# A change to a kernel

A Trainium2 kernel in raw Bass. Each change is traced through the code before it is run; then its result is given, and at the end why.

## The inputs

From the reference program:

~~~python
D_MODEL = 1024
BATCH = 1
SEQ = 256
DEPTH = 2
DEC_BATCH = 8
DEC_SEQ = 1
PAST_LEN = 2048
PAGE_SIZE = 128
N_EVEN = (DEPTH + 1) // 2
N_ODD = DEPTH // 2
MIX_WIDTH = D_MODEL
HG_HEADS = 4
HG_DK = 128
HG_DV = MIX_WIDTH // 2 // HG_HEADS
GLA_HEADS = 4
GLA_DV = MIX_WIDTH // 2 // GLA_HEADS
GLA_DK = GLA_DV // 2
GLA_RANK = 16
GLA_GATE_NORM = 16.0
ML_HEADS = 4
ML_DV = MIX_WIDTH // ML_HEADS
ML_DK = ML_DV // 2
CONV_W = 4
ML_QK = 2 * ML_HEADS * ML_DK
D_FF_DENSE = 2816
D_FF_EXPERT = 3584
N_EXPERTS = 8
TOP_K = 2
CHUNK = 64
EPS = 1e-5
ALPHA = (2.0 * DEPTH) ** 0.25
BETA = (8.0 * DEPTH) ** -0.25
EVEN_WIDTHS = (HG_HEADS * HG_DK, HG_HEADS * HG_DK, HG_HEADS * HG_DV, HG_HEADS * HG_DV,
               GLA_HEADS * GLA_DK, GLA_HEADS * GLA_DK, GLA_HEADS * GLA_DV, GLA_HEADS * GLA_DV,
               GLA_RANK)
EVEN_IN = (2 * HG_HEADS * HG_DK + 2 * HG_HEADS * HG_DV + 2 * GLA_HEADS * GLA_DK
           + 2 * GLA_HEADS * GLA_DV + GLA_RANK)
F32 = jnp.float32
~~~

The reference program's inputs, by name, type and shape:

~~~text
x_prompt: float32 [1, 256, 1024]
x_sample: float32 [8, 1, 1024]
state_hgrn: float32 [1, 8, 4, 128, 128]
state_gla: float32 [1, 8, 4, 64, 128]
state_mlstm_C: float32 [1, 8, 4, 128, 256]
state_mlstm_n: float32 [1, 8, 4, 128]
state_mlstm_m: float32 [1, 8, 4]
state_mlstm_conv: float32 [1, 8, 3, 1024]
w_in_even: float32 [1, 1024, 3600]
hg_lower_bounds: float32 [2, 512]
w_gk: float32 [1, 16, 256]
b_gk: float32 [1, 256]
gn_hg: float32 [1, 128]
gn_gla: float32 [1, 128]
w_out_even: float32 [1, 1024, 1024]
w1_dense: float32 [1, 1024, 2816]
w3_dense: float32 [1, 1024, 2816]
w2_dense: float32 [1, 2816, 1024]
w_in_odd: float32 [1, 1024, 3080]
b_gate_odd: float32 [1, 8]
conv_w: float32 [1, 4, 1024]
conv_b: float32 [1, 1024]
hn_w: float32 [1, 1024]
w_out_odd: float32 [1, 1024, 1024]
w_router: float32 [1, 1024, 8]
w1_moe: float32 [1, 8, 1024, 3584]
w3_moe: float32 [1, 8, 1024, 3584]
w2_moe: float32 [1, 8, 3584, 1024]
ln1_g: float32 [2, 1024]
ln1_b: float32 [2, 1024]
ln2_g: float32 [2, 1024]
ln2_b: float32 [2, 1024]
~~~

## The kernel

This version passes the check below. Parts that the changes do not touch are left out, as marked.

~~~python
import concourse.bass as bass
from concourse import mybir
from contextlib import ExitStack
import numpy as np
F32 = mybir.dt.float32
F32R = mybir.dt.float32r
I32 = mybir.dt.int32
U32 = mybir.dt.uint32
ALU = mybir.AluOpType
ACT = mybir.ActivationFunctionType
AX = mybir.AxisListType
P = 128
D = 1024
KD = D // P
NP_ = 256
NS = 8
N = NP_ + NS
DEPTH = 2
ALPHA = (2.0 * DEPTH) ** 0.25
EPS = 1e-5
CH = 64
# ... lines 22 to 29 left out
FD = 2816 // P
MH = 4
# ... lines 32 to 41 left out
NBLK = FE * P // BLK
GPJ = 3 * FE
NSPLIT = 4
# ... lines 45 to 66 left out
HF, GK, HI, GV, HQ, GQ, HGATE, GGATE = (0, 16, 20, 24, 4, 18, 8, 12)
OUT0_ORDER = [4, 5, 6, 7, 0, 1, 2, 3]
# ... lines 69 to 78 left out
LN_OF = [("ln1g0", "ln1b0"), ("ln2g0", "ln2b0"), ("ln1g1", "ln1b1"), ("ln2g1", "ln2b1")]
# ... lines 80 to 91 left out
def bc(ap, shape):
    return ap.to_broadcast(list(shape))
def decoder_step(nc, A):
    ctx = ExitStack()
    with ctx:
        filled = [SBUF_LOW]
        def sb(name, shape, dt=F32):
            filled[0] += -(-int(np.prod(shape[1:])) * 4 // 32) * 32
            assert filled[0] <= ARENA_AT, (name, filled[0], ARENA_AT)
            return ctx.enter_context(nc.sbuf_tensor(name, shape, dt))
# ... lines 102 to 104 left out
        def sem(name):
            return ctx.enter_context(nc.semaphore(name))
        ring = sb("ring", [P, RING, SLOT])
        con = sb("con", [P, NCON])
        whi, wlo = sb("whi", [P, NSPLIT, D], F32R), sb("wlo", [P, NSPLIT, D], F32R)
        high, low = sb("high", [P, KD * N], F32R), sb("low", [P, KD * N], F32R)
        Xh, Xl = (t[:, :].rearrange("p (k n) -> p k n", k=KD) for t in (high, low))
# ... lines 112 to 116 left out
        wrout = sb("wrout", [P, KD, NE])
        wgk = sb("wgk", [RANK, GPAIR * P])
        bgate = sb("bgate", [MH, 2])
        m0 = sb("m0", [MH, NS])
        X = sb("X", [P, KD, N])
        R = sb("R", [P, KD, N])
        SQ = sb("SQ", [P, KD, N])
# ... lines 124 to 129 stand in the diff
        def con_(n):
            a, b = CON[n]
            return con[:, a:b]
        def vec_(n, i=0, w=1):
            a = VEC[n][0] + i
            return vec[:, a:a + w]
        ident, ones = con_("ident"), con_("ones")
        eps, one = con_("eps"), con_("one")
# ... lines 138 to 154 left out
        S = region(KT * P).rearrange("p (j n) -> p j n", j=KT)
# ... lines 156 to 178 left out
        Xin = [(Xh, Xl), (Yh, Yl)] + [(Xh, Xl)] * 3
# ... lines 180 to 261 left out
        high_ready, low_ready = sem("high_ready"), sem("low_ready")
        xh_ready, xl_ready = sem("xh_ready"), sem("xl_ready")
        x_loaded, small_loaded, scan_mask_loaded = sem("x_loaded"), sem("small_loaded"), sem("scan_mask_loaded")
        state0_loaded, state1_loaded, conv_loaded = sem("state0_loaded"), sem("state1_loaded"), sem("conv_loaded")
        psum_ready = sem("psum_ready")
        bank_free = [sem(f"bank_free{b}") for b in range(8)]
        act_own, dve_own, pool_own = sem("act_own"), sem("dve_own"), sem("pool_own")
# ... lines 269 to 275 left out
        sph_ready, spg_ready, vq_ready = sem("sph_ready"), sem("spg_ready"), sem("vq_ready")
        snew_ready, s_final = sem("snew_ready"), sem("s_final")
# ... lines 278 to 283 stand in the diff
                                                              sem("qk_ready"), sem("og_ready"))
        lgi_ready, lga_ready, lgl_ready, rows_ready, exprow_ready = (sem("lgi_ready"), sem("lga_ready"), sem("lgl_ready"),
# ... lines 286 to 322 left out
        LS = {(n, i): s for s, (n, i, _) in enumerate(loads)}
# ... lines 324 to 350 left out
        J = {n: i for i, n in enumerate(jobs)}
        NJOB = len(jobs)
        assert len(J) == NJOB
        tiles = [(LS[("w_in0", IN0[s - s % 2])], s % 2, ("z", IN0[s])) for s in range(28)]
        tiles += [(LS[("w_out0", i - i % 3)], i % 3, ("mix", 0, i)) for i in range(KD)]
        T13 = len(tiles)
        tiles += [(LS[("w13", f)], i, (n, f)) for f in range(FD) for i, n in enumerate(("h1", "h3"))]
        T2 = len(tiles)
        tiles += [(LS[("w2", f - f % 3)], f % 3, ("w2", f)) for f in range(FD)]
        TIN1 = len(tiles)
        tiles += [(LS[("w_in1", l[0])], m, ("y", i)) for l in IN1_LOADS for m, i in enumerate(l)]
        TOUT1 = len(tiles)
# ... lines 363 to 375 stand in the diff
        def wait_h_free(eng, f):
            if f < KD:
                eng.wait_ge(psum_ready, J[("h3", FD - 1)] + 1)
            else:
                eng.wait_ge(w2_used, f - KD + 1)
        def see(eng, name):
            eng.wait_ge(psum_ready, J[name] + 1)
            return bank[J[name] % 8]
        def freed(name):
            return bank_free[J[name] % 8]
        def wait_taken(eng, name):
            eng.wait_ge(bank_free[J[name] % 8], J[name] // 8 + 1)
# ... lines 388 to 391 left out
        class Own:
            def __init__(self, eng, s):
                self.eng, self.s, self.n = eng, s, 0
            def settle(self, ins):
                ins.then_inc(self.s, 1)
                self.n += 1
                self.eng.wait_ge(self.s, self.n)
            def start(self, ins):
                ins.then_inc(self.s, 1)
                self.n += 1
            def wait(self):
                self.eng.wait_ge(self.s, self.n)
# ... lines 404 to 437 left out
        def _(pe):
            at = [0]
            def job(name):
                assert jobs[at[0]] == name, (jobs[at[0]], name)
                n = at[0]
                at[0] += 1
                if n >= 8:
                    pe.wait_ge(bank_free[n % 8], n // 8)
                return bank[n % 8]
            def done(ins):
                ins.then_inc(psum_ready, 1)
# ... lines 449 to 452 left out
            def split_product(out, xh, xl, wh, wl, start, stop):
                pe.matmul(out, xh, wh, start=start, stop=False)
                pe.matmul(out, xh, wl, start=False, stop=False)
                return pe.matmul(out, xl, wh, start=False, stop=stop)
            def projection(first, last, stage):
                for g in range(first, last):
                    out = job(tiles[g][2])[:, 0:N]
                    pe.wait_ge(low_ready, g + 1)
                    for n, c in enumerate(OUT0_ORDER if stage == 1 else range(KD)):
                        if g == first:
                            pe.wait_ge(xl_ready, KD * stage + n + 1)
                        w = slice(c * P, (c + 1) * P)
                        hi, lo = Xin[stage]
                        mm = split_product(out, whi[:, g % NSPLIT, w], wlo[:, g % NSPLIT, w], hi[:, c, :], lo[:, c, :],
                                           n == 0, n == KD - 1)
                    done(mm)
            def projection_by_inputs(first, last, stage):
                outs = [job(tiles[g][2])[:, 0:N] for g in range(first, last)]
# ... lines 471 to 481 stand in the diff
            pe.wait_ge(x_loaded, 32)
            out = job("gr")[0:RANK, 0:N]
            done(product(out, lambda c: wgr[:, c, :], lambda c: X[:, c, :], KD))
# ... lines 485 to 495 left out
            def turned_values(m):
                last = (HI if m < 2 else GV) + 2 * (m % 2) + 1
                wait_taken(pe, ("z", last))
# ... lines 499 to 509 left out
            def scores(part, pair):
                out = job((part, pair))
                j0, j1 = (0, HG) if part == "sch" else (HG, KT)
                first = heads_of(j0)[0]
                for c in (2 * pair, 2 * pair + 1):
                    lo = CH * (c % 2)
# ... lines 516 to 521 left out
            def updates_h(c):
                lo, a = CH * (c % 2), c // 2
# ... lines 524 to 528 left out
            def updates_g(c):
                lo, a = CH * (c % 2), c // 2
# ... lines 531 to 537 left out
            def outputs(part, c):
                lo, a = CH * (c % 2), c // 2
                j0, j1 = (0, HG) if part == "oh" else (HG, KT)
                first = heads_of(j0)[0]
# ... lines 542 to 657 left out
                square_sum(h)
            projection(24, 25, 0)
# ... lines 660 to 682 stand in the diff
                for j in range(KD):
                    if f == 0:
# ... lines 685 to 696 stand in the diff
                for c in range(KD):
                    for i in range(2):
                        mm = pe.matmul(out[32 * i:32 * i + MH, 0:N], wgate[:, c, i * MH:(i + 1) * MH], X[:, c, :],
                                       start=(c == 0), stop=(c == KD - 1))
                done(mm)
# ... lines 702 to 723 left out
            def key_scores(h):
                pe.wait_ge(qk_ready, max(QK1.index(h), QK1.index(MH + h)) + 1)
# ... lines 726 to 845 left out
            projection(T + 23, T + 24, 3)
# ... lines 847 to 854 stand in the diff
                mm = pe.matmul(out, wrout[:, k, :], X[:, k, :], start=(k == 0), stop=(k == KD - 1))
            done(mm)
# ... lines 857 to 878 left out
            def wait_bank(b):
                pe.wait_ge(bank_free[b], len(range(b, NJOB, 8)))
# ... lines 881 to 915 left out
            def down(j, b, first=0, end=8):
# ... lines 917 to 920 left out
                last = b == NBLK - 1
# ... lines 922 to 975 left out
            more = pe.value_load(nmore[0:1, 0:1], min_val=0, max_val=MAXPASS - 1)
# ... lines 977 to 983 stand in the diff
            A_ = nc.scalar.activation
# ... lines 985 to 991 left out
            def round_input(src, k, to=Xh):
                A_(to[:, k, :], src[:, k, :], ACT.Copy).then_inc(xh_ready, 1)
            def round_tile(g):
                load, part, _ = tiles[g]
                act.wait_ge(slot_loaded[load % RING], 16 * (load // RING + 1))
                if g >= NSPLIT:
                    wait_tile_used(act, g - NSPLIT)
                A_(whi[:, g % NSPLIT, :], ring[:, load % RING, part * D:(part + 1) * D], ACT.Copy).then_inc(high_ready, 1)
# ... lines 1000 to 1121 left out
            for h in range(HG):
                A_(SQ[:, h, :], o0[:, h, :], ACT.Square).then_inc(osq_ready, 1)
# ... lines 1124 to 1129 left out
            for h in range(HG, HV):
                A_(SQ[:, h, :], o0[:, h, :], ACT.Square).then_inc(osq_ready, 1)
# ... lines 1132 to 1140 left out
                act.wait_ge(y_ready, i + 1)
                round_input(gate0, HG + i, Yh)
# ... lines 1143 to 1176 stand in the diff
                own.settle(take(("h1", f), sil[:, f % 2, :], ACT.Silu))
                act.nop().then_inc(freed(("h1", f)), 1)
                act.nop().then_inc(silu_ready, 1)
                round_tile(T13 + 2 * f + NSPLIT)
                round_tile(T13 + 2 * f + 1 + NSPLIT)
            def round_hidden(f):
                act.wait_ge(h_ready, f + 1)
                wait_h_free(act, f)
# ... lines 1185 to 1195 stand in the diff
            act.dma_start(state[:, 0:8192], A["state1"]).then_inc(state1_loaded, 16)
            def tap(i):
                n = QK1.index(i)
                z = see(act, ("y", i))
                if n >= 3:
                    act.wait_ge(qk_ready, n - 2)
                A_(uc[:, n % 3, :], z[:, 0:N], ACT.Identity, scale=vec_("convw3", i), bias=vec_("convb", i)).then_inc(tap_ready, 1)
                A_(tail[:, i, :], z[:, NP_ - 3:NP_], ACT.Copy).then_inc(tap_ready, 1)
                A_(us[:, i, 3, :], z[:, NP_:N], ACT.Copy).then_inc(tap_ready, 1)
            def sigmoid(i):
# ... lines 1206 to 1211 left out
                A_(sg[:, n % 2, :], sg[:, n % 2, :], ACT.Exp, scale=-1.0).then_inc(sg_ready, 1)
            def take_values1(i):
                take(("y", V1 + i), v1[:, i, :], ACT.Copy).then_inc(freed(("y", V1 + i)), 1)
            def take_gate1(i):
# ... lines 1216 to 1218 left out
                A_(og[:, i, :], og[:, i, :], ACT.Exp, scale=-1.0).then_inc(og_ready, 1)
# ... lines 1220 to 1349 left out
            own.wait()
# ... lines 1351 to 1363 left out
            A_(hssq, h1[:, :, NP_:N], ACT.Square).then_inc(hssq_ready, 1)
# ... lines 1365 to 1369 left out
            A_(stds, stds, ACT.Exp, scale=-0.5).then_inc(stds_ready, 1)
            act.wait_ge(psum_ready, J[("y", IN1[23])] + 1)
# ... lines 1372 to 1375 left out
            scaled_states(0)
# ... lines 1377 to 1384 stand in the diff
                if g % 3 == 0:
                    act.wait_ge(slot_loaded[s % RING], 16 * (s // RING + 1) + j * (16 * FE // RING))
                if not first:
                    act.wait_ge(granule_used, j * GPJ + (g + 1))
                A_(whi[:, g % NSPLIT, :], ring[:, s % RING, (g % 3) * D:(g % 3 + 1) * D], ACT.Copy).then_inc(whi_ready, 1)
# ... lines 1390 to 1394 left out
            for t, (t0, n) in enumerate(TT):
# ... lines 1396 to 1401 left out
                if t == 1:
                    act.wait_ge(route1, 1)
                    A_(w12[:, 0, :], w12[:, 0, :], ACT.Exp).then_inc(route2, 1)
# ... lines 1405 to 1412 left out
            def expert(j, last=False):
                nc.scalar.preload_act_table_set("silu_and_others")
                for g in range(AHEAD, GPJ):
                    round_granule(j, g)
                    if g in SILU_AT:
                        b = SILU_AT[g]
                        act.wait_ge(granule_used, j * GPJ + (W13_AT[b] + 8 + NSPLIT))
                        A_(sE, bank[2 * (b % 2)], ACT.Silu).then_inc(silE_ready, 1)
                    if g in TURNED_AT:
                        b = TURNED_AT[g]
                        act.wait_ge(t_psum, j * NBLK + (b + 1))
                        A_(hTh[:, b % 2].rearrange("p f n -> p (f n)"), bank[TURN_BANK], ACT.Copy).then_inc(hTh_ready, 1)
# ... lines 1425 to 1429 left out
                A_(yh[:, 0:BLK], bank[4], ACT.Copy).then_inc(yh_ready, 1)
                act.wait_ge(granule_used, j * GPJ + (GPJ + NSPLIT))
                A_(yh[:, BLK:D], bank[5], ACT.Copy).then_inc(yh_ready, 1)
# ... lines 1433 to 1439 left out
            more = act.value_load(nmore[0:1, 0:1], min_val=0, max_val=MAXPASS - 1)
# ... lines 1441 to 1447 stand in the diff
            V = nc.vector
            def rest_of_input(src, k, stage):
                dve.wait_ge(xh_ready, KD * stage + (OUT0_ORDER.index(k) if stage == 1 else k) + 1)
                hi, lo = Xin[stage]
                V.tensor_tensor(lo[:, k, :], src[:, k, :], hi[:, k, :].bitcast(F32), ALU.subtract).then_inc(xl_ready, 1)
            def rest_of_tiles(first, last):
                for g in range(first, last):
                    load, part, _ = tiles[g]
                    dve.wait_ge(high_ready, g + 1)
                    V.tensor_tensor(wlo[:, g % NSPLIT, :], ring[:, load % RING, part * D:(part + 1) * D],
                                    whi[:, g % NSPLIT, :].bitcast(F32), ALU.subtract).then_inc(low_ready, 1)
# ... lines 1459 to 1462 left out
            V.tensor_tensor(lbt[:, 0, :], vec_("lb0", 0, HG), vec_("lb1", 0, HG), ALU.subtract).then_inc(lb_diff_ready, 1)
            dve.wait_ge(lb_ready, 1)
            V.tensor_scalar(lbt[:, 2, :], lbt[:, 1, :], -1.0, 1.0, ALU.mult, ALU.add).then_inc(lbc_ready, 1)
# ... lines 1466 to 1631 left out
            def sample_state(i):
                b, s0 = i // 3, S0[:, :, i // 3, :]
                if i % 3 == 0:
                    own.start(V.tensor_tensor(Sp[0], vb[:, b], bc(ks[:, :, b:b + 1], [P, KT, P]), ALU.mult))
                elif i % 3 == 1:
                    own.start(V.tensor_tensor(s0, s0, bc(as0[:, :, b:b + 1], [P, KT, P]), ALU.mult))
                else:
# ... lines 1639 to 1688 stand in the diff
                dve.wait_ge(h_ready, f + 1)
                dve.nop().then_inc(freed(("h3", f)), 1)
                rest_of_tiles(T13 + 2 * f + NSPLIT, T13 + 2 * f + NSPLIT + 2)
# ... lines 1692 to 1696 left out
            def rest_of_hidden(f):
                dve.wait_ge(hh_ready, f + 1)
# ... lines 1699 to 1705 stand in the diff
                    for t0, n in TT:
                        V.tensor_scalar(tokens[:, t0:t0 + n], con_("iota")[:, 0:n], float(t0 - N), None, ALU.add).then_inc(token_ready, 1)
                rest_of_tiles(T2 + f + NSPLIT, T2 + f + NSPLIT + 1)
# ... lines 1709 to 1716 stand in the diff
                u, s = see(dve, ("y", i)), uc[:, n % 3, :]
                dve.wait_ge(tap_ready, 3 * n + 3)
                for d in range(1, 4):
                    w = vec_(f"convw{3 - d}", i)
                    own.start(V.scalar_tensor_tensor(out=s[:, d:NP_], in0=u[:, 0:NP_ - d], scalar=w, in1=s[:, d:NP_],
                                                     op0=ALU.mult, op1=ALU.add))
                    own.start(V.scalar_tensor_tensor(out=s[:, NP_:N], in0=us[:, i, 3 - d, :], scalar=w, in1=s[:, NP_:N],
                                                     op0=ALU.mult, op1=ALU.add))
                    own.wait()
# ... lines 1726 to 1731 left out
            def arguments(h):
# ... lines 1733 to 1738 left out
                own.wait()
# ... lines 1740 to 1816 left out
            def centre_samples():
                mean = see(dve, "hms")[:, 0:MH * NS].rearrange("p (h b) -> p h b", h=MH)
# ... lines 1819 to 1829 left out
            def new_sample_state(b, first, n):
                dve.wait_ge(vb1_loaded[b], 16)
                dve.wait_ge(kv_ready, b + 1)
                for h in range(first, first + n):
                    own.start(V.scalar_tensor_tensor(out=Cs[:, h, b, :], in0=vb1[b][:, h * MDV:(h + 1) * MDV],
                                                     scalar=ki[:, h, b:b + 1], in1=Cs[:, h, b, :], op0=ALU.mult, op1=ALU.add))
                if first + n == MH:
                    own.wait()
                    dve.nop().then_inc(cnew_ready, 1)
# ... lines 1839 to 1946 left out
            gated1(3)
# ... lines 1948 to 1955 stand in the diff
                V.tensor_tensor(wlo[:, g % NSPLIT, :], ring[:, s % RING, (g % 3) * D:(g % 3 + 1) * D],
                                whi[:, g % NSPLIT, :].bitcast(F32), ALU.subtract).then_inc(wlo_ready, 1)
# ... lines 1958 to 1960 left out
            for t, (t0, n) in enumerate(TT):
                own.start(V.tensor_scalar(picked[:, t, 0:1], token[:, 0:1], float(t0 - N), None, ALU.add))
            own.wait()
# ... lines 1964 to 1966 left out
            own.wait()
# ... lines 1968 to 1970 left out
            own.wait()
            for t in range(3):
                own.start(V.max_index(idx[:, t, :], mx[:, t, :], L[:, t, :]))
            V.tensor_tensor(w12[:, 0, :], mx[:, :, 1], mx[:, :, 0], ALU.subtract).then_inc(route1, 1)
            own.wait()
# ... lines 1976 to 1979 left out
            own.wait()
# ... lines 1981 to 2050 left out
            def expert(j, last=False):
                slots(j)
                for g in range(AHEAD, GPJ):
# ... lines 2054 to 2059 left out
                    if g in TURNED_AT:
                        b = TURNED_AT[g]
                        dve.wait_ge(hTh_ready, j * NBLK + (b + 1))
                        V.tensor_tensor(hTl[:, b % 2].rearrange("p f n -> p (f n)"), bank[TURN_BANK],
                                        hTh[:, b % 2].bitcast(F32).rearrange("p f n -> p (f n)"),
                                        ALU.subtract).then_inc(hT_ready, 1)
# ... lines 2066 to 2078 left out
                for k in range(KD):
                    dve.wait_ge(sc_psum, j * KD + (k + 1))
                    V.tensor_tensor(R[:, k, :], R[:, k, :], bank[SCATTER_BANK[k]][:, 0:N], ALU.add)\
                     .then_inc(r_ready if last else sc_added, 1)
                    if k % 2 == 1 and not last:
                        rest_of_granule(j, GPJ + NSPLIT + k // 2)
            with dve.Fori(0, more * NE + (NE - 1)) as j:
# ... lines 2086 to 2092 stand in the diff
            Pv = nc.gpsimd
            for j in range(GPAIR):
# ... lines 2095 to 2100 stand in the diff
                .then_inc(zero_stored, 16)
            n = 0
# ... lines 2103 to 2107 left out
            pool.wait_ge(psum_ready, J[("mix", 0, KD - 1)] + 1)
# ... lines 2109 to 2111 left out
            for i in range(2):
                r = slice(GLA_DK * i, GLA_DK * (i + 1))
                for j in range(GPAIR):
                    pool.dma_start(vb[r, :, HG + j, :], bc(wide[:, j, i, :].unsqueeze(0), [GLA_DK, NS, P])).then_inc(vb_loaded, 16)
            pool.wait_ge(snew_ready, NS)
            pool.dma_start(A["o_state0s"], state[:, 0:6144]).then_inc(stored0, 16)
# ... lines 2118 to 2183 left out
def _layout(i):
# ... lines 2185 to 2190 left out
    hq, hf, hi, hg, gq, gk, gv, gg, gr = (w[:, s:e] for s, e in zip(ends[:-1], ends[1:]))
# ... lines 2192 to 2256 left out
~~~

## The check

Each version is built for the chip and then run in the instruction-level simulator with its race detector on. The run must end, and the outputs must be finite and agree with the reference within bounds. A version can fail by a data race, a semaphore race, a deadlock, NaN or inf, wrong values, a read of memory that it has not written, or a refusal by the build. The simulator fills memory that was never written with NaN and refuses most reads of bytes that still belong to an earlier tile.

## Change 1, to the kernel above

~~~diff
--- before.py
+++ after.py
@@ -124,6 +124,7 @@
         state = in_arena("state", [P, STATE], F32, ARENA - STATE)
         arena = in_arena("arena", [P, ARENA], F32, 0)
         nm = sb("nm", [P, N])
+        part = sb("part", [P, P])
         lbt = sb("lbt", [P, 3, HG])
         bank = [ctx.enter_context(nc.psum_tensor(f"bank{b}", [P, 512], F32))[:, :] for b in range(8)]
         spare = lbt[:, 0, 0:1]
@@ -278,6 +279,8 @@
         osq_ready, rms_ready, on_ready, y_ready = sem("osq_ready"), sem("rms_ready"), sem("on_ready"), sem("y_ready")
         r_ready, centred, sq_ready, rstd_ready, scaled, x_ready = (sem("r_ready"), sem("centred"), sem("sq_ready"),
                                                                   sem("rstd_ready"), sem("scaled"), sem("x_ready"))
+        part_ready, shift_ready, based, shifted = sem("part_ready"), sem("shift_ready"), sem("based"), sem("shifted")
+        sqsum_ready, meansq_ready, var_ready = sem("sqsum_ready"), sem("meansq_ready"), sem("var_ready")
         silu_ready, h_ready = sem("silu_ready"), sem("h_ready")
         hh_ready, hl_ready, w2_used = sem("hh_ready"), sem("hl_ready"), sem("w2_used")
         tap_ready, conv_done, sg_ready, qk_ready, og_ready = (sem("tap_ready"), sem("conv_done"), sem("sg_ready"),
@@ -363,13 +366,21 @@
         tiles += [(LS[("w_out1", i - i % 3)], i % 3, ("mix", 2, i)) for i in range(KD)]
         TOUT0, NT = 28, len(tiles)
         last_tile = {load: n for n, (load, _, _) in enumerate(tiles)}
+        SQ_ORDER = [[2, 3, 0, 1, 4, 5, 6, 7], [2, 3, 4, 0, 1, 5, 6, 7], [2, 3, 0, 1, 4, 5, 6, 7]]
+        def squares_at(n, k):
+            return KD * n + SQ_ORDER[n].index(k) + 1
+        def shift_bank(n):
+            return bank[J[("mix", n, 1)] % 8]
+        SCALE_PARTS = [(0, 1), (1, 2), (2, 4), (4, 6), (6, 8)]
+        def scaled_at(n, k):
+            return len(SCALE_PARTS) * n + [i for i, (a, b) in enumerate(SCALE_PARTS) if a <= k < b][0] + 1
         def wait_slot_used(eng, load):
             eng.wait_ge(low_ready, last_tile[load] + 1)
         def wait_tile_used(eng, g):
             name = tiles[g][2]
             if name[0] != "w2":
                 eng.wait_ge(psum_ready, J[name] + 1)
-            elif name[1] < FD - 1:
+            elif name[1] < FD - 2:
                 eng.wait_ge(w2_used, name[1] + 1)
             else:
                 eng.wait_ge(psum_ready, J[("mix", 1, KD - 1)] + 1)
@@ -471,11 +482,14 @@
                 pe.wait_ge(low_ready, last)
                 hi, lo = Xin[stage]
                 for c in range(KD):
+                    w = slice(c * P, (c + 1) * P)
+                    pe.wait_ge(xh_ready, KD * stage + c + 1)
+                    for g, out in zip(range(first, last), outs):
+                        pe.matmul(out, whi[:, g % NSPLIT, w], hi[:, c, :], start=(c == 0), stop=False)
+                        pe.matmul(out, wlo[:, g % NSPLIT, w], hi[:, c, :], start=False, stop=False)
                     pe.wait_ge(xl_ready, KD * stage + c + 1)
-                    w = slice(c * P, (c + 1) * P)
-                    for g in range(first, last):
-                        mm = split_product(outs[g - first], whi[:, g % NSPLIT, w], wlo[:, g % NSPLIT, w], hi[:, c, :], lo[:, c, :],
-                                           c == 0, c == KD - 1)
+                    for g, out in zip(range(first, last), outs):
+                        mm = pe.matmul(out, whi[:, g % NSPLIT, w], lo[:, c, :], start=False, stop=(c == KD - 1))
                         if c == KD - 1:
                             done(mm)
             projection(0, 1, 0)
@@ -660,23 +674,68 @@
             for h in range(HG, HV):
                 square_sum(h)
             projection(25, TOUT0, 0)
-            def layernorm(n):
-                out = job(("mean", n)) if n < 3 else bank[0]
+            def shift_sum(n):
+                pe.wait_ge(part_ready, 1)
+                wait_taken(pe, ("mix", n, 1))
+                for k in range(2):
+                    pe.wait_ge(r_ready, KD * n + k + 1)
+                    mm = pe.matmul(shift_bank(n)[:, 0:N], part[:], R[:, k, :], start=(k == 0), stop=(k == 1))
+                mm.then_inc(shift_ready, 1)
+            def centred_sum(n, k):
+                pe.wait_ge(r_ready, KD * n + k + 1)
+                return pe.matmul(bank[J[("mean", n)] % 8][:, 0:N], ones, R[:, k, :], start=(k == 2), stop=(k == KD - 1))
+            def pair_square_sums(n, stop=False):
+                pe.wait_ge(sqsum_ready, n + 1)
+                for k in range(2):
+                    mm = pe.matmul(bank[J[("var", n)] % 8][:, 0:N], ones, SQ[:, k, :], start=(n != 1 and k == 0), stop=False)
+                return mm
+            def square_sum_of(n, k, start=False, stop=False):
+                pe.wait_ge(sq_ready, squares_at(n, k))
+                return pe.matmul(bank[J[("var", n)] % 8][:, 0:N], ones, SQ[:, k, :], start=start, stop=stop)
+            def open_sums(n):
+                job(("mean", n))
+            def open_square_sums(n):
+                pe.wait_ge(based, 3 * (n + 1))
+                pe.wait_ge(shifted, n + 1)
+                job(("var", n))
+            def out_projection(first, stage, n):
+                projection(first, first + 3, stage)
+                shift_sum(n)
+                projection(first + 3, first + KD - 1, stage)
+                g = first + KD - 1
+                out = job(tiles[g][2])[:, 0:N]
+                open_sums(n)
+                open_square_sums(n)
+                pe.wait_ge(low_ready, g + 1)
+                hi, lo = Xin[stage]
+                for i, c in enumerate(OUT0_ORDER if stage == 1 else range(KD)):
+                    w = slice(c * P, (c + 1) * P)
+                    mm = split_product(out, whi[:, g % NSPLIT, w], wlo[:, g % NSPLIT, w], hi[:, c, :], lo[:, c, :],
+                                       i == 0, i == KD - 1)
+                    if i in (2, 4):
+                        centred_sum(n, i)
+                        centred_sum(n, i + 1)
+                    if i == 6:
+                        centred_sum(n, 6)
+                        pair_square_sums(n)
+                done(mm)
+                square_sum_of(n, 6)
+                done(centred_sum(n, 7))
+                done(square_sum_of(n, 7, stop=True))
+            def layernorm():
                 for k in range(KD):
-                    pe.wait_ge(r_ready, KD * n + k + 1)
-                    mm = pe.matmul(out[:, 0:N], ones, R[:, k, :], start=(k == 0), stop=(k == KD - 1))
+                    pe.wait_ge(r_ready, KD * 3 + k + 1)
+                    mm = pe.matmul(bank[0][:, 0:N], ones, R[:, k, :], start=(k == 0), stop=(k == KD - 1))
                 mm.then_inc(psum_ready, 1)
-                out = job(("var", n)) if n < 3 else bank[1]
                 for k in range(KD):
-                    pe.wait_ge(sq_ready, KD * n + k + 1)
-                    mm = pe.matmul(out[:, 0:N], ones, SQ[:, k, :], start=(k == 0), stop=(k == KD - 1))
+                    pe.wait_ge(sq_ready, KD * 3 + k + 1)
+                    mm = pe.matmul(bank[1][:, 0:N], ones, SQ[:, k, :], start=(k == 0), stop=(k == KD - 1))
                 mm.then_inc(psum_ready, 1)
-            projection(TOUT0, T13, 1)
-            layernorm(0)
+            out_projection(TOUT0, 1, 0)
             projection_by_inputs(T13, T13 + 3, 2)
             projection(T13 + 3, T2, 2)
             outs = []
-            for f in range(FD):
+            for f in range(FD - 2):
                 g = T2 + f
                 pe.wait_ge(low_ready, g + 1)
                 pe.wait_ge(hl_ready, f + 1)
@@ -685,12 +744,34 @@
                         outs.append(job(("mix", 1, j))[:, 0:N])
                     w = slice(j * P, (j + 1) * P)
                     mm = split_product(outs[j], whi[:, g % NSPLIT, w], wlo[:, g % NSPLIT, w], Xh[:, f % KD, :], Xl[:, f % KD, :],
-                                       f == 0, f == FD - 1)
-                    if f == FD - 1:
-                        done(mm)
-                if f < FD - 1:
-                    mm.then_inc(w2_used, 1)
-            layernorm(1)
+                                       f == 0, False)
+                mm.then_inc(w2_used, 1)
+            pe.wait_ge(low_ready, T2 + FD)
+            pe.wait_ge(hl_ready, FD)
+            for j in range(KD):
+                w = slice(j * P, (j + 1) * P)
+                for f in range(FD - 2, FD):
+                    g = T2 + f
+                    mm = split_product(outs[j], whi[:, g % NSPLIT, w], wlo[:, g % NSPLIT, w], Xh[:, f % KD, :], Xl[:, f % KD, :],
+                                       False, f == FD - 1)
+                done(mm)
+                if j == 2:
+                    shift_sum(1)
+                if j == 5:
+                    open_sums(1)
+                    centred_sum(1, 2)
+                    centred_sum(1, 3)
+                if j == 6:
+                    centred_sum(1, 4)
+            centred_sum(1, 5)
+            open_square_sums(1)
+            square_sum_of(1, 4, start=True)
+            square_sum_of(1, 5)
+            centred_sum(1, 6)
+            square_sum_of(1, 6)
+            done(centred_sum(1, 7))
+            pair_square_sums(1)
+            done(square_sum_of(1, 7, stop=True))
             def gate_logits():
                 pe.wait_ge(x_ready, 2 * KD)
                 out = job("gg")
@@ -847,8 +928,7 @@
             head_square(3)
             pe.wait_ge(hssq_ready, 1)
             sample_mean("hvs", hssq)
-            projection(TOUT1, NT, 4)
-            layernorm(2)
+            out_projection(TOUT1, 4, 2)
             out = job("lgT")[0:NE, 0:N]
             for k in range(KD):
                 pe.wait_ge(x_ready, 2 * KD + k + 1)
@@ -977,7 +1057,7 @@
             with pe.Fori(0, more * NE + (NE - 1)) as j:
                 expert(j)
             expert(more * NE + (NE - 1), last=True)
-            layernorm(3)
+            layernorm()
         @block.scalar
         def _(act):
             own = Own(act, act_own)
@@ -1143,34 +1223,43 @@
             for h in range(HG):
                 act.wait_ge(y_ready, HG + h + 1)
                 round_input(gate0, h, Yh)
-            for i in range(KD):
+            def square(n, k):
+                if k < 2:
+                    act.wait_ge(shifted, n + 1)
+                else:
+                    act.wait_ge(r_ready, KD * n + k + 1)
+                A_(SQ[:, k, :], R[:, k, :], ACT.Square).then_inc(sq_ready, 1)
+            def deviation(n):
+                see(act, ("mean", n))
+                act.wait_ge(sqsum_ready, n + 1)
+                A_(SQ[:, 2, :], bank[J[("mean", n)] % 8][:, 0:N], ACT.Square, scale=1.0 / D).then_inc(meansq_ready, 1)
+                act.wait_ge(var_ready, n + 1)
+                own.settle(A_(nm[:], nm[:], ACT.Ln, bias=eps))
+                A_(nm[:], nm[:], ACT.Exp, scale=-0.5).then_inc(rstd_ready, 1)
+            def gained(n, k):
+                act.wait_ge(scaled, scaled_at(n, k))
+                gain, shift = vec_(LN_OF[n][0], k), vec_(LN_OF[n][1], k)
+                if n < 2:
+                    A_(Xh[:, k, :], R[:, k, :], ACT.Identity, scale=gain, bias=shift).then_inc(xh_ready, 1)
+                A_(X[:, k, :], R[:, k, :], ACT.Identity, scale=gain, bias=shift).then_inc(x_ready, 1)
+            def layernorm(n, g=None):
+                deviation(n)
+                for k in range(KD):
+                    gained(n, k)
+                    if k == 5 and n < 2:
+                        round_tile(g)
+            for i in range(3):
                 round_tile(TOUT0 + i + NSPLIT)
-            def layernorm(n):
-                for k in range(KD):
-                    if k % 2 == 0:
-                        act.wait_ge(centred, KD // 2 * n + k // 2 + 1)
-                    A_(SQ[:, k, :], R[:, k, :], ACT.Square).then_inc(sq_ready, 1)
-                if n != 2:
-                    nc.scalar.preload_act_table_set("natural_log_exp_and_others")
-                if n < 3:
-                    out = see(act, ("var", n))
-                else:
-                    act.wait_ge(psum_ready, NJOB + 2)
-                    out = bank[1]
-                own.settle(A_(nm[:], out[:, 0:N], ACT.Ln, scale=1.0 / D, bias=eps))
-                if n < 3:
-                    act.nop().then_inc(freed(("var", n)), 1)
-                A_(nm[:], nm[:], ACT.Exp, scale=-0.5).then_inc(rstd_ready, 1)
-                for k in range(KD):
-                    act.wait_ge(scaled, KD * n + k + 1)
-                    if n < 2:
-                        A_(Xh[:, k, :], R[:, k, :], ACT.Identity, bias=vec_(LN_OF[n][1], k)).then_inc(xh_ready, 1)
-                    else:
-                        A_(X[:, k, :], R[:, k, :], ACT.Identity, bias=vec_(LN_OF[n][1], k)).then_inc(x_ready, 1)
-                if n < 2:
-                    for k in range(KD):
-                        A_(X[:, k, :], R[:, k, :], ACT.Identity, bias=vec_(LN_OF[n][1], k)).then_inc(x_ready, 1)
-            layernorm(0)
+            square(0, 2)
+            round_tile(TOUT0 + 3 + NSPLIT)
+            for k in (3, 0, 1):
+                square(0, k)
+            for i in range(4, KD - 1):
+                round_tile(TOUT0 + i + NSPLIT)
+                square(0, i)
+            nc.scalar.preload_act_table_set("natural_log_exp_and_others")
+            square(0, 7)
+            layernorm(0, T13 + 3)
             for f in range(FD):
                 if f >= 2:
                     act.wait_ge(h_ready, f - 1)
@@ -1185,11 +1274,17 @@
                 A_(Xh[:, f % KD, :], hT[:, f, :], ACT.Copy).then_inc(hh_ready, 1)
             for f in range(HAHEAD):
                 round_hidden(f)
-            for f in range(FD):
+            for f in range(FD - 2):
                 round_tile(T2 + f + NSPLIT)
                 if f + HAHEAD < FD:
                     round_hidden(f + HAHEAD)
-            layernorm(1)
+            nc.scalar.preload_act_table_set("natural_log_exp_and_others")
+            for k in SQ_ORDER[1][0:6]:
+                square(1, k)
+            round_tile(TIN1 + 2)
+            square(1, 6)
+            square(1, 7)
+            layernorm(1, TIN1 + 3)
             act.wait_ge(stored0, 32)
             act.dma_start(us[:, :, 0:3, :].rearrange("p j r b -> p j (r b)"), A["conv0"]).then_inc(conv_loaded, 16)
             act.dma_start(n0, A["n0"]).then_inc(conv_loaded, 16)
@@ -1377,8 +1472,14 @@
             for i in range(NSPLIT):
                 round_tile(TOUT1 + NSPLIT + i)
                 scaled_states(i + 1)
+                if i >= 2:
+                    square(2, i)
+            square(2, 0)
+            square(2, 1)
             for b in range(NSPLIT + 1, NS):
                 scaled_states(b)
+                square(2, b - 1)
+            square(2, 7)
             layernorm(2)
             def round_granule(j, g, first=False):
                 s = NL + g // 3
@@ -1441,7 +1542,17 @@
             with act.Fori(0, more * NE + (NE - 1)) as j:
                 expert(j)
             expert(more * NE + (NE - 1), last=True)
-            layernorm(3)
+            for k in range(KD):
+                if k % 2 == 0:
+                    act.wait_ge(centred, k // 2 + 1)
+                A_(SQ[:, k, :], R[:, k, :], ACT.Square).then_inc(sq_ready, 1)
+            nc.scalar.preload_act_table_set("natural_log_exp_and_others")
+            act.wait_ge(psum_ready, NJOB + 2)
+            own.settle(A_(nm[:], bank[1][:, 0:N], ACT.Ln, scale=1.0 / D, bias=eps))
+            A_(nm[:], nm[:], ACT.Exp, scale=-0.5).then_inc(rstd_ready, 1)
+            for k in range(KD):
+                act.wait_ge(scaled, len(SCALE_PARTS) * 3 + k + 1)
+                A_(X[:, k, :], R[:, k, :], ACT.Identity, bias=vec_(LN_OF[3][1], k)).then_inc(x_ready, 1)
         @block.vector
         def _(dve):
             own = Own(dve, dve_own)
@@ -1639,50 +1750,102 @@
                     own.wait()
                     V.tensor_tensor(s0, s0, Sp[0], ALU.add).then_inc(snew_ready, 1)
                     dve.wait_ge(snew_ready, b + 1)
-            SPLIT_IN = {0: [(TOUT0 + NSPLIT + k,) for k in range(KD)],
-                        1: [()] * KD,
-                        2: [(TOUT1 + NSPLIT + k,) for k in range(NSPLIT)] + [()] * 4}
-            def residual(n):
-                for k in range(KD):
-                    for g in SPLIT_IN[n][k]:
-                        rest_of_tiles(g, g + 1)
-                    V.scalar_tensor_tensor(out=R[:, k, :], in0=X[:, k, :], scalar=ALPHA, in1=see(dve, ("mix", n, k))[:, 0:N],
-                                           op0=ALU.mult, op1=ALU.add).then_inc(r_ready, 1)
-                    dve.wait_ge(r_ready, KD * n + k + 1)
-                    dve.nop().then_inc(freed(("mix", n, k)), 1)
-                    if n == 2 and k < NSPLIT:
-                        new_sample_state(k // 2, 2 * (k % 2), 2)
-                    elif n == 2 and k < KD - 1:
-                        new_sample_state(k - 2, 0, MH)
-            def layernorm(n):
-                if n < 3:
-                    out = see(dve, ("mean", n))
+            def residual(n, k):
+                V.scalar_tensor_tensor(out=R[:, k, :], in0=X[:, k, :], scalar=ALPHA, in1=see(dve, ("mix", n, k))[:, 0:N],
+                                       op0=ALU.mult, op1=ALU.add).then_inc(r_ready, 1)
+                dve.wait_ge(r_ready, KD * n + k + 1)
+                dve.nop().then_inc(freed(("mix", n, k)), 1)
+            def base(n, k):
+                dve.wait_ge(shift_ready, n + 1)
+                V.scalar_tensor_tensor(out=R[:, k:k + 2, :], in0=X[:, k:k + 2, :], scalar=ALPHA,
+                                       in1=bc(shift_bank(n)[:, 0:N].unsqueeze(1), [P, 2, N]),
+                                       op0=ALU.mult, op1=ALU.subtract).then_inc(based, 1)
+            def centred_residual(n, k):
+                dve.wait_ge(based, 3 * n + k // 2)
+                V.tensor_tensor(R[:, k, :], R[:, k, :], see(dve, ("mix", n, k))[:, 0:N], ALU.add).then_inc(r_ready, 1)
+                dve.wait_ge(r_ready, KD * n + k + 1)
+                dve.nop().then_inc(freed(("mix", n, k)), 1)
+            def centred_first(n):
+                dve.wait_ge(shift_ready, n + 1)
+                V.tensor_tensor(R[:, 0:2, :], R[:, 0:2, :], bc(shift_bank(n)[:, 0:N].unsqueeze(1), [P, 2, N]), ALU.subtract)\
+                    .then_inc(shifted, 1)
+            def pair_squares(n, fours=True):
+                dve.wait_ge(sq_ready, max(squares_at(n, k) for k in range(4)))
+                pair = V.tensor_tensor(SQ[:, 0:2, :], SQ[:, 0:2, :], SQ[:, 2:4, :], ALU.add)
+                if not fours:
+                    pair.then_inc(sqsum_ready, 1)
+                    dve.wait_ge(sqsum_ready, n + 1)
                 else:
-                    dve.wait_ge(psum_ready, NJOB + 1)
-                    out = bank[0]
-                for i in range(KD // 2):
-                    r = R[:, 2 * i:2 * i + 2, :]
-                    V.scalar_tensor_tensor(out=r, in0=bc(out[:, 0:N].unsqueeze(1), [P, 2, N]), scalar=-1.0 / D, in1=r,
-                                           op0=ALU.mult, op1=ALU.add).then_inc(centred, 1)
-                if n == 2:
-                    for b in range(NS - 3, NS):
-                        new_sample_state(b, 0, MH)
+                    own.settle(pair)
+            def more_squares(n):
+                dve.wait_ge(sq_ready, squares_at(n, 5))
+                V.tensor_tensor(SQ[:, 0:2, :], SQ[:, 0:2, :], SQ[:, 4:6, :], ALU.add).then_inc(sqsum_ready, 1)
+                dve.wait_ge(sqsum_ready, n + 1)
+            def less_mean(n, k):
+                return V.tensor_tensor(R[:, k:k + 2, :], R[:, k:k + 2, :], bc(SQ[:, 3, :].unsqueeze(1), [P, 2, N]), ALU.subtract)
+            def scale(n, part):
+                a, b = SCALE_PARTS[part]
+                V.tensor_tensor(R[:, a:b, :], R[:, a:b, :], bc(nm[:].unsqueeze(1), [P, b - a, N]), ALU.mult).then_inc(scaled, 1)
+            def rest_of_x(n, k):
+                dve.wait_ge(xh_ready, KD * (n + 2) + k + 1)
+                dve.wait_ge(x_ready, KD * n + k + 1)
+                V.tensor_tensor(Xl[:, k, :], X[:, k, :], Xh[:, k, :].bitcast(F32), ALU.subtract).then_inc(xl_ready, 1)
+            def layernorm(n, g=None):
+                own.settle(V.tensor_scalar(SQ[:, 3, :], see(dve, ("mean", n))[:, 0:N], 1.0 / D, None, ALU.mult))
+                dve.wait_ge(meansq_ready, n + 1)
+                dve.nop().then_inc(freed(("mean", n)), 1)
+                V.scalar_tensor_tensor(out=nm[:], in0=see(dve, ("var", n))[:, 0:N], scalar=1.0 / D, in1=SQ[:, 2, :],
+                                       op0=ALU.mult, op1=ALU.subtract).then_inc(var_ready, 1)
+                dve.wait_ge(sq_ready, KD * (n + 1))
+                own.start(less_mean(n, 0))
+                own.start(less_mean(n, 2))
+                dve.wait_ge(var_ready, n + 1)
+                dve.nop().then_inc(freed(("var", n)), 1)
                 dve.wait_ge(rstd_ready, n + 1)
-                dve.wait_ge(centred, KD // 2 * (n + 1))
-                if n < 3:
-                    dve.nop().then_inc(freed(("mean", n)), 1)
-                for k in range(KD + 1):
-                    if k < KD:
-                        V.scalar_tensor_tensor(out=R[:, k, :], in0=R[:, k, :], scalar=vec_(LN_OF[n][0], k), in1=nm[:],
-                                               op0=ALU.mult, op1=ALU.mult).then_inc(scaled, 1)
-                    if n < 2 and k >= 1:
-                        dve.wait_ge(xh_ready, KD * (n + 2) + k)
-                        V.scalar_tensor_tensor(out=Xl[:, k - 1, :], in0=R[:, k - 1, :], scalar=vec_(LN_OF[n][1], k - 1),
-                                               in1=Xh[:, k - 1, :].bitcast(F32), op0=ALU.add, op1=ALU.subtract).then_inc(xl_ready, 1)
-                if n >= 2:
-                    dve.wait_ge(x_ready, KD * (n + 1))
-            residual(0)
-            layernorm(0)
+                own.wait()
+                scale(n, 0)
+                scale(n, 1)
+                scale(n, 2)
+                if n < 2:
+                    rest_of_x(n, 0)
+                own.start(less_mean(n, 4))
+                if n < 2:
+                    rest_of_x(n, 1)
+                own.wait()
+                scale(n, 3)
+                if n < 2:
+                    rest_of_x(n, 2)
+                own.start(less_mean(n, 6))
+                if n < 2:
+                    rest_of_x(n, 3)
+                own.wait()
+                scale(n, 4)
+                if n < 2:
+                    rest_of_x(n, 4)
+                    rest_of_x(n, 5)
+                    rest_of_tiles(g, g + 1)
+                    rest_of_x(n, 6)
+                    rest_of_x(n, 7)
+            def out_tile(n, k, g=None, state=None):
+                if k < 2:
+                    residual(n, k)
+                else:
+                    if k % 2 == 0:
+                        base(n, k)
+                    centred_residual(n, k)
+                    if k == 3:
+                        centred_first(n)
+                if g is not None:
+                    rest_of_tiles(g, g + 1)
+                if state is not None:
+                    new_sample_state(*state)
+                if k == 6:
+                    pair_squares(n)
+            for k in range(KD - 1):
+                out_tile(0, k, g=TOUT0 + NSPLIT + k)
+            more_squares(0)
+            out_tile(0, 7)
+            layernorm(0, T13 + 3)
             for f in range(FD):
                 dve.wait_ge(silu_ready, f + 1)
                 V.tensor_tensor(hT[:, f, :], sil[:, f % 2, :], see(dve, ("h3", f))[:, 0:N], ALU.mult).then_inc(h_ready, 1)
@@ -1699,7 +1862,7 @@
                 V.tensor_tensor(Xl[:, f % KD, :], hT[:, f, :], Xh[:, f % KD, :].bitcast(F32), ALU.subtract).then_inc(hl_ready, 1)
             for f in range(HAHEAD):
                 rest_of_hidden(f)
-            for f in range(FD):
+            for f in range(FD - 2):
                 if f < 3:
                     sample_state(FD - 1 + f)
                 if f == 3:
@@ -1709,8 +1872,21 @@
                 if f + HAHEAD < FD:
                     rest_of_hidden(f + HAHEAD)
             dve.wait_ge(x_ready, KD)
-            residual(1)
-            layernorm(1)
+            residual(1, 0)
+            residual(1, 1)
+            base(1, 2)
+            centred_residual(1, 2)
+            centred_residual(1, 3)
+            base(1, 4)
+            centred_residual(1, 4)
+            centred_first(1)
+            centred_residual(1, 5)
+            base(1, 6)
+            centred_residual(1, 6)
+            centred_residual(1, 7)
+            pair_squares(1, fours=False)
+            rest_of_tiles(TIN1 + 2, TIN1 + 3)
+            layernorm(1, TIN1 + 3)
             dve.wait_ge(stored0, 32)
             def convolution(i):
                 n = QK1.index(i)
@@ -1948,8 +2124,17 @@
             gated_samples1(3)
             for k in range(2, KD):
                 rest_of_input(og, k, 4)
-            residual(2)
+            for k in range(NSPLIT):
+                out_tile(2, k, g=TOUT1 + NSPLIT + k, state=(k // 2, 2 * (k % 2), 2))
+            for k in range(NSPLIT, KD - 1):
+                out_tile(2, k, state=(k - 2, 0, MH))
+            new_sample_state(5, 0, MH)
+            more_squares(2)
+            out_tile(2, 7)
             layernorm(2)
+            for b in range(6, NS):
+                new_sample_state(b, 0, MH)
+            dve.wait_ge(x_ready, KD * 3)
             def rest_of_granule(j, g):
                 s = NL + g // 3
                 dve.wait_ge(whi_ready, j * GPJ + (g + 1))
@@ -2086,7 +2271,17 @@
                 expert(j)
             expert(more * NE + (NE - 1), last=True)
             dve.wait_ge(r_ready, 4 * KD)
-            layernorm(3)
+            dve.wait_ge(psum_ready, NJOB + 1)
+            for i in range(KD // 2):
+                pair = R[:, 2 * i:2 * i + 2, :]
+                V.scalar_tensor_tensor(out=pair, in0=bc(bank[0][:, 0:N].unsqueeze(1), [P, 2, N]), scalar=-1.0 / D, in1=pair,
+                                       op0=ALU.mult, op1=ALU.add).then_inc(centred, 1)
+            dve.wait_ge(rstd_ready, 4)
+            dve.wait_ge(centred, KD // 2)
+            for k in range(KD):
+                V.scalar_tensor_tensor(out=R[:, k, :], in0=R[:, k, :], scalar=vec_(LN_OF[3][0], k), in1=nm[:],
+                                       op0=ALU.mult, op1=ALU.mult).then_inc(scaled, 1)
+            dve.wait_ge(x_ready, KD * 4)
             dve.nop().then_inc(out_ready, 1)
         @block.gpsimd
         def _(pool):
@@ -2095,6 +2290,8 @@
                 Pv.memset(q0[GLA_DK:P, HG + 2 * j, :], 0.0).then_inc(q_zeroed, 1)
                 Pv.memset(q0[0:GLA_DK, HG + 2 * j + 1, :], 0.0).then_inc(q_zeroed, 1)
             pool.wait_ge(q_zeroed, GL)
+            Pv.memset(part[:], 1.0 / (2 * P)).then_inc(part_ready, 1)
+            pool.wait_ge(part_ready, 1)
             Pv.iota(token[:, 0:1], [[0, 1]], base=0, channel_multiplier=1).then_inc(token_ready, 1)
             pool.wait_ge(small_loaded, 16 * 7)
             pool.dma_start(xrows[N:N + 1].rearrange("o (a n) -> o a n", a=KD), bc(con_("neg")[0:1].unsqueeze(1), [1, KD, P]))\
~~~

### Trace

1. The diff, hunk by hunk.
- SBUF: adds `part` [P,P].
- Semaphores: adds `part_ready, shift_ready, based, shifted, sqsum_ready, meansq_ready, var_ready`.
- Helpers: adds `SQ_ORDER`, `shift_bank` (bank of mix n,1) and `SCALE_PARTS`. The w2 boundary moves to FD-2.
- PE: `projection_by_inputs` splits its xh/xl waits. Adds `shift_sum`, `centred_sum`, the square sums and `out_projection`. The last two w2 tiles run per output. The final `layernorm()` uses banks 0 and 1.
- ACT: `square`, `deviation`, `gained`, with tile rounding moved.
- DVE: `base`, `centred_residual`, `centred_first`, pair sums, `less_mean`, `scale`, `rest_of_x`, and sample states reordered.
- Pool: memset of `part`.

2. `part`. Pool writes 1/256 and increments `part_ready`. PE waits for it before `part[:]`. Operands are fp32 SBUF with 128 output partitions, which is legal. Growth is 512 B per partition. The arena limit is in omitted lines, so no total can be formed.

3. Does `shift_sum` overwrite live PSUM? `wait_taken(pe, ("mix", n, 1))` requires DVE's free, which follows `r_ready`. The job eight later is `("var", n)` if mean and var follow the eight mix jobs. `open_square_sums` waits `based` 3(n+1) and `shifted` n+1, so all four DVE readers are finished. Mean takes the mix-0 bank. The zero regions are different banks, so the open groups do not clear one another.

4. Is the mean right? After subtracting (sum R0+R1)/256, tiles 0 and 1 sum to zero over their 256 values. `centred_sum` covers k=2..7, start at 2, stop at 7. The squares for n=0 and 2 are pair (0+2+4, 1+3+5), 6, 7. For n=1 they are 4, 5, 6, pair (0+2, 1+3), 7. Each tile is counted once. Variance is sum/D minus (mean/D)^2, and eps enters in Ln.

5. Layer 0 deadlock question. ACT rounds TOUT0+4..6, then square 2 at `r_ready` 3. DVE reaches it after `base(0,2)`, which waits `shift_ready` 1, sent after mix 0..2. ACT then rounds TOUT0+7 after mix 3. DVE tile 3 increments `shifted` before asking for that tile, so squares 0 and 1 proceed. At k=6 DVE needs four squares, which are available. `sqsum_ready` 1 comes before mix 7, so PE's i=6 wait is met. Tile T13+3 moves to the normalization; `projection_by_inputs` needs only `low_ready` T13+3. This closes.

6. w2 tail, FD=22. The loop gives `w2_used` up to 20. `wait_tile_used` asks at most name 19, value 20. Tiles 20 and 21 use psum_ready of mix(1,7). ACT rounds TIN1 and TIN1+1 in the loop (f=18,19), then TIN1+2, then TIN1+3 at k=5. PE at j=2 asks for R0 and R1; at j=5 for R2 and R3, whose mix results are complete. The largest hidden wait is 14. HAHEAD is omitted and must be at least 2 to cover hidden 21. This closes on the printed lines.

7. Layer 1 output. ACT order is squares 2,3,0,1,4,5,6,7, which matches `SQ_ORDER[2]`. DVE state 4 follows `scaled_states(4)`; state 5 follows `scaled_states(5)`, before square 4. States 6 and 7 follow the normalization. Full `scaled_states` waits are not printed. No printed cycle appears.

8. DVE same-engine dependencies. The VectorE page warns that its drain does not protect a read after write. `centred_residual` waits `based`, `centred_first` follows `r_ready` waits, `pair` is settled, `sqsum_ready` is awaited, and `less_mean` pairs meet `own.wait()` before `scale`. `SQ[:, 3]` is settled. Writes to R wait `sq_ready` KD*(n+1), so ACT has read it; PE's mean marker covers its reads. ACT settles Ln before Exp, and DVE waits `rstd_ready`. All are ordered.

9. X and Xl. ACT writes Xh, then X, each marked. `rest_of_x` waits both before subtracting. Scaling counts are five per stage, so stage 3 begins at 15, matching `len(SCALE_PARTS) * 3 + k + 1`. `centred` is now incremented only in the last stage, 1..4. `sq_ready` begins there at 24 and `rstd_ready` reaches 4. Counts agree.

10. Who touches the mean bank after its marker? ACT runs `see(act, ("mean", n))`, waits `sqsum_ready`, then `A_(SQ[:, 2, :], bank[J[("mean", n)] % 8][:, 0:N], ACT.Square...)`. DVE runs `V.tensor_scalar(SQ[:, 3, :], see(dve, ("mean", n))[:, 0:N], ...)`. For n=0 both need mean's psum_ready, and `sqsum_ready` 1 has already arrived because PE needed it before mix 7.

11. Does anything order these two reads? DVE's `dve.wait_ge(meansq_ready, n + 1)` stands after its own read is settled. ACT has no wait on that read; its next wait, `var_ready`, comes after its own. So both engines may read 264 columns on all 128 partitions of one bank at once. The `freed` nop protects only the next PE writer.

12. Is a read against a read harmless? The Trainium skill, PSUM page, states that ScalarE and VectorE reading one bank and quadrant together raise a collision and mostly return wrong data. The old normalization had DVE read mean and ACT read var, in separate banks. The tap code has DVE wait for all three ACT reads of its bank (`3 * n + 3`). The new pair has no such order, for n=0, 1 and 2 alike.

13. Weighing. Counts, values, dependencies and progress close on the printed lines. The one unordered contact is the mean bank, met first in `layernorm(0, T13 + 3)`, where both readers wake on the same marker. Whether the race detector counts two reads as a bank conflict is the remaining doubt; without that, the version would pass. The forecast is a PSUM bank conflict at the first normalization.

Verdict before the run: it fails with a data race (chance of passing: 46 in 100).

### Result

The version failed with a data race.

~~~text
PsumBankConflict: PSUM bank conflict (core 0): Activation READ(bank4) and the earlier DVE READ(bank4) both use PSUM bank 4, partitions 0-31, and nothing orders them: the earlier instruction is DVE instruction #149 and engine Activation is only synchronized with DVE instructions through #148.
Prior Instruction I-9933 : DVE TensorScalarPtr wait:S[psum_ready]>=85 out=[dt.float32@SQ_set+792:[[2112, 128], [1, 264]]] in=[dt.float32@bank4_set:[[512, 128], [1, 264]], 0.0009765625] op0=AluOpType.mult reverse0=False op1=AluOpType.bypass reverse1=False apply_transpose=False is_tensor_scalar_addr=False is_scalar_tensor_tensor=False is_tensor_tensor_scan=False negate_second_output=False  update:S[dve_own]++1
Current Instruction I-7631 : ACT Activation wait:S[sqsum_ready]>=1 out=[dt.float32@SQ_set+528:[[2112, 128], [1, 264]]] in=[dt.float32@bank4_set:[[512, 128], [1, 264]], 0, 0.0009765625, 0] func=ActivationFunctionType.Square  update:S[meansq_ready]++1
~~~

## Trying a fix

Step 11 found it: DVE instruction #149, the mean read behind psum_ready>=85 and scaled by 0.0009765625, and ACT's Square behind sqsum_ready>=1 both read bank 4; ACT is synchronized only through #148. DVE's meansq_ready wait must precede its read, at all three normalizations.

~~~diff
--- before.py
+++ after.py
@@ -1792,6 +1792,6 @@
                 V.tensor_tensor(Xl[:, k, :], X[:, k, :], Xh[:, k, :].bitcast(F32), ALU.subtract).then_inc(xl_ready, 1)
             def layernorm(n, g=None):
+                dve.wait_ge(meansq_ready, n + 1)
                 own.settle(V.tensor_scalar(SQ[:, 3, :], see(dve, ("mean", n))[:, 0:N], 1.0 / D, None, ALU.mult))
-                dve.wait_ge(meansq_ready, n + 1)
                 dve.nop().then_inc(freed(("mean", n)), 1)
                 V.scalar_tensor_tensor(out=nm[:], in0=see(dve, ("var", n))[:, 0:N], scalar=1.0 / D, in1=SQ[:, 2, :],
~~~

ACT raises meansq_ready when its Square completes, so the DVE read now follows it, and the bank is still freed only after both. No count or allocation changes. ACT's path to that Square needs nothing from the moved DVE read, and DVE already waited there, so no new cycle arises. The remaining risk is a second fault that the early stop hid, in the later layers or the left-out state waits. Chance of passing: 79 in 100.

The patched version passed the check.

The run confirms that the `meansq_ready` wait ahead of DVE's read closes the conflict in stages 0, 1 and 2; the patched version was not run on a chip. The patch cures the fault and gives up only the overlap of the two mean reads. The cause's "must precede its read" is too strong: ACT's Square waiting for DVE's read to complete would also order the pair.

## Why change 1 failed

The rule comes from the message and the Trainium skill's PSUM page: two engines on one bank and quadrant must be ordered, reads against reads included. Before the change DVE read the mean and ACT the variance, in separate banks. By that page a chip would be harmed whenever the reads overlap: error 1004 and mostly wrong data. The chip was not run.

The trace in hindsight. Steps 10 to 12 decided it, and they hold. The result settles the doubt of step 13: the detector does count two reads as a bank conflict. Rested on left-out lines: the space total in step 2, the job order in step 3, `HAHEAD` in step 6 and the waits of `scaled_states` in step 7. The failing run stopped at stage 0 and does not test the later stages; the patched version, which leaves those lines as they are, ran through them.

To carry over. When a change lets ACT and DVE both access one PSUM bank on the same quadrant, reads and different columns included, check that one engine's access is ordered after the other's completion; a `psum_ready` marker that both readers wait for does not order their two reads against each other, and a wait placed after the read does not hold that read back.
